# A change to a kernel

A Trainium2 kernel in raw Bass. Each change is traced through the code before it is run; then its result is given, and at the end why.

## The inputs

From the reference program:

~~~python
D_MODEL = 1024
BATCH = 1
SEQ = 256
DEPTH = 2
DEC_BATCH = 8
DEC_SEQ = 1
PAST_LEN = 1024
PAGE_SIZE = 128
CONV_W = D_MODEL // 4
CONV_K = 31
POOL_W = D_MODEL // 4
POOL_WINDOWS = (2, 4, 8, 16)
POOL_GROUPS = len(POOL_WINDOWS)
POOL_GW = POOL_W // POOL_GROUPS
POOL_BUF = max(POOL_WINDOWS) - 1
HEAD_DIM = 64
ATTN_W = D_MODEL - CONV_W - POOL_W
N_HEADS = ATTN_W // HEAD_DIM
N_KV_HEADS = 2
IDX_HEADS = 4
IDX_DIM = 64
INDEX_TOPK = 256
ROPE_THETA = 500000.0
ROPE_FRAC = 4
Q_BLOCK = 128
D_FF = 2816
D_MIX = CONV_W + POOL_W + ATTN_W
NORM_EPS = 1e-6
IN_SPLITS = (2 * CONV_W, POOL_W, ATTN_W, N_KV_HEADS * HEAD_DIM, N_KV_HEADS * HEAD_DIM,
             IDX_HEADS * IDX_DIM, IDX_DIM, IDX_HEADS)
D_IN = sum(IN_SPLITS)
kernel_name = 'hymba_conv_pool_dsa_decoder_step'
~~~

The reference program's inputs, by name, type and shape:

~~~text
x_prompt: float32 [1, 256, 1024]
x_sample: float32 [8, 1, 1024]
cache_k: float32 [2, 80, 128, 2, 64]
cache_v: float32 [2, 80, 128, 2, 64]
cache_kidx: float32 [2, 80, 128, 64]
state_conv: float32 [2, 8, 30, 256]
state_pool: float32 [2, 8, 15, 256]
page_table: int32 [8, 8]
ffn1_norm_pre: float32 [2, 1024]
ffn1_w_gate: float32 [2, 1024, 2816]
ffn1_w_up: float32 [2, 1024, 2816]
ffn1_w_down: float32 [2, 2816, 1024]
ffn1_norm_post: float32 [2, 1024]
mix_norm_pre: float32 [2, 1024]
w_in: float32 [2, 1024, 1860]
conv_dw: float32 [2, 31, 256]
conv_dw_bias: float32 [2, 256]
conv_ln_gain: float32 [2, 256]
conv_ln_bias: float32 [2, 256]
conv_pw: float32 [2, 256, 256]
pool_w: float32 [2, 4, 64, 64]
pool_scale: float32 [2, 256]
w_out: float32 [2, 1024, 1024]
mix_norm_post: float32 [2, 1024]
ffn2_norm_pre: float32 [2, 1024]
ffn2_w_gate: float32 [2, 1024, 2816]
ffn2_w_up: float32 [2, 1024, 2816]
ffn2_w_down: float32 [2, 2816, 1024]
ffn2_norm_post: float32 [2, 1024]
~~~

## The kernel

This version passes the check below. Parts that the changes do not touch are left out, as marked.

~~~python
from contextlib import ExitStack
import numpy as np
import concourse.bass as bass
from concourse import mybir
F32, F32R, I32 = mybir.dt.float32, mybir.dt.float32r, mybir.dt.int32
AL = mybir.AluOpType
ACT = mybir.ActivationFunctionType
AX = mybir.AxisListType
D, DFF, DEPTH = 1024, 2816, 2
NP, NB = 256, 8
NT = NP + NB
KD, KF = D // 128, DFF // 128
HD, NH, IH = 64, 8, 4
PAGE, NPG = 128, 8
PAST = PAGE * NPG
TOPK_P, TOPK_S = 64, 256
CK, PB = 31, 15
EPS = 1e-6
SCALE = HD ** -0.5
U_FFN = 3 * KF
N_IN, N_OUT = 16, 8
U_MIX = U_FFN
U_FFN2 = U_MIX + N_IN + N_OUT
UNITS = U_FFN2 + U_FFN
RAW, SPLIT, KV = 6, 3, 4
TAIL = 3
PRE1, POST1, PREM, POSTM, PRE2, POST2, PRE1N = (8 * i for i in range(7))
DW = 56
DWB, LNG, LNB, PSC = DW + 2 * CK, DW + 2 * CK + 2, DW + 2 * CK + 4, DW + 2 * CK + 6
NPAR = PSC + 2
C_ID, C_PERM, C_DUP, C_DUPP, C_SWAP, C_ONE = (128 * i for i in range(6))
C_COS = 768
C_SIN = C_COS + NT
C_CNT = C_SIN + NT
C_CA0 = C_CNT + 2 * NT
C_CA1 = C_CA0 + 128
C_WIM = C_CA1 + 256
C_WXM = C_WIM + 32
C_OWN = C_WXM + 128
NCONST = C_OWN + 128
SHIFTS = (27, 23, 19, 15, 11, 7, 3, 0)
NS = PAST + 1
BIG = 1e30
TAKEN = -2e38
SIGNALS = dict(
    w_hi=UNITS, w_lo=UNITS, unit_done=UNITS,
    gs=2 * KF, silu=2 * KF, us=2 * KF, mid=2 * KF, h_hi=2 * KF, h_lo=2 * KF,
    y_done=14, y_out=24, sq_post=24, mm_post=24, rms_post=3, y_new=24, h_new=24,
    x_hi=24, x_lo=24, sq_pre=24, mm_pre=24, rms_pre=3, rstd=3,
    chunk=15, perm=8, rope=8, wi_t=1, wi_mask=1, wi_x=1, wi_w=1, swap=1, lq=1,
    idx_p=4, idx_relu=4, v_t=1, v_nat=1, count=8, digit=8, conv_s=1, idx_d=1, idx_dr=1, idx_s=1, idx_x=1, pool_c=1,
    mask_p=1, mask_s=1, la=1,
    s_p=4, s_masked=4, p_exp=4, p_norm=4, p_t=8, p_tc=8, o_p=4, o_hi=4, o_lo=4,
    s_s=1, s_smax=1, p_sexp=1, p_snorm=1, p_st=1, p_stc=1, k_used=8, v_used=8, o_sc=1, o_st=1, o_ms=1,
    o_shi=1, o_slo=1, dg=1,
    tanh=2, glu=2, tap=CK, conv=CK, c_sum=1, c_cent=1, c_sq=1, c_var=1, c_rms=1, c_norm=1, c_silu=1,
    c_hi=1, c_lo=1, c_out=1, c_ohi=1, c_olo=1,
    pool_x=1, pool_y=1, pl_hi=1, pl_lo=1, pl_ohi=1, pl_olo=1,
    step=400, pstep=60, astep=40,
)
FIRST = dict(w_hi=3, w_lo=3, x_hi=8, x_lo=8, sq_pre=8, mm_pre=8, rms_pre=1, rstd=1,
             unit_done=1, gs=1, us=1, mid=1, h_lo=1)
def build(nc, xT, wts, par, cst, ptab, digits, kT, vC, kxT, scT, spT,
          yT, okT, ovT, okiT, ocP, ocS, opP, opS):
    ctx = ExitStack()
    with ctx:
        at = [nc.sbuf_base + 64 - nc.sbuf_base % 64]
        def place(name, shape, dt, where=at):
            n = 4 * int(np.prod(shape[1:]))
            t = nc.alloc_sbuf_tensor_at(name, shape, dt, offset=where[0])
            where[0] += -(-n // 32) * 32
            assert where[0] <= nc.sbuf_usable_end, (name, where[0])
            return t
        raw = place("raw", [128, RAW, 1024], F32)
        w_hi = place("w_hi", [128, SPLIT, 1024], F32R)
        w_lo = place("w_lo", [128, SPLIT, 1024], F32R)
        h = place("h", [128, KD, NT], F32)
        x_hi = place("x_hi", [128, KD, NT], F32R)
        y_at, vx_at = [at[0]], [at[0] - 4 * KD * NT]
        x_lo = place("x_lo", [128, KD, NT], F32R)
# ... lines 81 to 90 left out
        sq = place("sq", [128, KD, NT], F32)
# ... lines 92 to 96 left out
        rstd = place("rstd", [128, NT], F32)
        junk = place("junk", [128, 8], F32)
        pars = place("pars", [128, NPAR], F32)
# ... lines 100 to 106 left out
        LA = place("LA", [128, NB, 64], F32)
        LQ = place("LQ", [128, 4, 32], F32)
# ... lines 109 to 118 left out
        X = place("X", [128, NS], F32, s1)
# ... lines 120 to 131 left out
        Z = place("Z", [128, NS], F32)
# ... lines 133 to 167 left out
        PS = ctx.enter_context(nc.psum_tensor("PS", [128, 8, 512], F32))
        sem = {n: ctx.enter_context(nc.semaphore(n)) for n in SIGNALS}
        raw_full = [ctx.enter_context(nc.semaphore(f"raw_full{i}")) for i in range(RAW)]
        kv_full = [ctx.enter_context(nc.semaphore(f"kv_full{i}")) for i in range(KV)]
        result = ctx.enter_context(nc.semaphore("result"))
        vx_full = ctx.enter_context(nc.semaphore("vx_full"))
        vx_late = ctx.enter_context(nc.semaphore("vx_late"))
        setup, inputs, tables, pars_full, kx_full, state_full, stored = (
            ctx.enter_context(nc.semaphore(n))
# ... lines 177 to 179 left out
        ones = con[:, C_ONE:C_ONE + 128]
        def at_layer(L, name, k):
            return L * SIGNALS[name] + (k + FIRST.get(name, 0))
        ffn_loop = (KF - 1) // 3
        @block.sync
        def _(sp):
            def unit(n, i=0):
                if not isinstance(i, int) or n >= RAW:
                    sp.wait_ge(sem["w_hi"], i * RAW + (n - RAW + 1))
                    sp.wait_ge(sem["w_lo"], i * RAW + (n - RAW + 1))
                src = wts[n] if isinstance(i, int) else \
                    wts[bass.ds(i * RAW + n, 1)].rearrange("a p n -> p (a n)")
                sp.dma_start(raw[:, n % RAW, :], src).then_inc(raw_full[n % RAW], 16)
            def page(n):
                return sp.value_load(tab[0:1, n:n + 1] if isinstance(n, int) else tab[0:1, bass.ds(n, 1)], min_val=0, max_val=kT.shape[1] - 1)
            def cache(src, L, b, g, at):
                sp.dma_start(kv[:, b % KV, bass.ds(g * PAGE, PAGE)] if not isinstance(g, int) else
                             kv[:, b % KV, g * PAGE:g * PAGE + PAGE],
                             src[L, bass.ds(at, 1)].rearrange("b p n -> (b p) n")) \
                    .then_inc(kv_full[b % KV], 16)
            def batch(src, L, b, places, name, k):
                sp.wait_ge(sem[name], at_layer(L, name, k))
                for g in range(NPG):
                    cache(src, L, b, g, places[g])
            def first_values(L, b, places):
                for g in range(NPG):
                    sp.dma_start(vx[:, b, g * PAGE:g * PAGE + PAGE],
                                 vC[L, bass.ds(places[b][g], 1)].rearrange("b p n -> (b p) n")).then_inc(vx_full, 16)
            sp.dma_start(pars[:, :], par[0]).then_inc(inputs, 16)
            sp.dma_start(h[:, :, :], xT).then_inc(inputs, 16)
            sp.dma_start(con[:, C_ONE:C_COS], cst[:, C_ONE:C_COS]).then_inc(inputs, 16)
            for n in range(4):
                unit(n)
            sp.dma_start(con[:, 0:C_ONE], cst[:, 0:C_ONE]).then_inc(tables, 16)
            sp.dma_start(con[:, C_COS:], cst[:, C_COS:]).then_inc(tables, 16)
            sp.dma_start(tab[:, :], ptab).then_inc(tables, 16)
            sp.dma_start(radi[:, 0:len(SHIFTS)], digits).then_inc(tables, 16)
            for n in range(4, RAW):
                unit(n)
            sp.wait_ge(tables, 64)
            for L in range(DEPTH):
                n = L * UNITS + RAW
# ... lines 222 to 240 left out
                places = {b: [page(g + b * NPG) for g in range(NPG)] for b in (*range(KV, NB), 0, 1)}
                sp.wait_ge(sem["unit_done"], at_layer(L, "unit_done", U_MIX + N_IN - 1))
                first_values(L, 0, places)
                for b in range(KV, NB):
# ... lines 245 to 251 left out
                last = (L + 1) * UNITS + (RAW if L + 1 < DEPTH else TAIL)
                with sp.Fori(0, (last - n) // RAW) as i:
                    for j in range(RAW):
                        unit(n + j, i)
                for n in range(last - (last - n) % RAW, last):
                    unit(n)
            for d in range(KD):
                sp.wait_ge(sem["h_new"], at_layer(DEPTH - 1, "h_new", SIGNALS["h_new"] - KD + d + 1))
                sp.dma_start(yT[:, d, :], h[:, d, :]).then_inc(result, 16)
            sp.wait_ge(result, KD * 16)
        def raw_ready(e, L, u, i=0):
            e.wait_ge(raw_full[u % RAW], L * (16 * UNITS // RAW) + i * 16 + 16 * (u // RAW + 1))
        def split_free(e, L, u, i=0):
            e.wait_ge(sem["unit_done"], at_layer(L, "unit_done", i * RAW + (u - SPLIT + 1)))
        @block.scalar
        def _(act):
            def split(L, u, i=0, first=False):
                raw_ready(act, L, u, i)
                if not first:
                    split_free(act, L, u, i)
                act.activation(w_hi[:, u % SPLIT, :], raw[:, u % RAW, :], ACT.Copy).then_inc(sem["w_hi"], 1)
            def warm(i, func):
                act.activation(junk[:, i:i + 1], epsb[:, 0:1], func)
            def pre(L, k0, gain, u):
                for d in range(KD):
                    act.wait_ge(sem["h_new"], at_layer(L, "h_new", k0 + d + 1))
                    act.activation(x_hi[:, d, :], h[:, d, :], ACT.Copy,
                                   scale=pars[:, gain + d:gain + d + 1]).then_inc(sem["x_hi"], 1)
                    act.activation(sq[:, d, :], h[:, d, :], ACT.Square).then_inc(sem["sq_pre"], 1)
                split(L, u)
                act.wait_ge(sem["mm_pre"], at_layer(L, "mm_pre", k0 + KD))
                act.activation(rstd[:, :], PS[:, 7, 0:NT], ACT.Sqrt,
                               scale=1.0 / D, bias=epsb[:, 0:1]).then_inc(sem["rms_pre"], 1)
            def post(L, n, nxt):
                for d in range(KD):
                    if n == 1:
                        act.wait_ge(sem["unit_done"], at_layer(L, "unit_done", U_MIX + N_IN + d + 1))
                    elif d < KD - 1:
                        act.wait_ge(sem["y_done"], at_layer(L, "y_done", 7 * (n // 2) + d + 1))
                    else:
                        act.wait_ge(sem["unit_done"], at_layer(L, "unit_done", U_FFN if n == 0 else UNITS))
                    act.activation(y[:, d, :], PS[:, d, 0:NT], ACT.Copy).then_inc(sem["y_out"], 1)
                split(L, (U_FFN, U_FFN2, UNITS)[n] + 1)
                act.wait_ge(sem["mm_post"], at_layer(L, "mm_post", 8 * n + 8))
                four, at = (1, 0) if n == 1 else (4, 1)
                act.activation(rstd_post[:, :], PS[:, 0, 0:NT], ACT.Sqrt,
                               scale=four / D, bias=epsb[:, at:at + 1]).then_inc(sem["rms_post"], 1)
                pre(L, 8 * n, nxt, (U_FFN, U_FFN2, UNITS)[n] + 2)
                warm(1 + n, ACT.Tanh if n == 0 else ACT.Silu)
            def ffn(L, u0, f0):
                def silu(f, i=0):
                    act.wait_ge(sem["gs"], at_layer(L, "gs", i * 3 + (f0 + f + 1)))
                    act.activation(gs[:, f % 3, :], gs[:, f % 3, :], ACT.Silu).then_inc(sem["silu"], 1)
                def hi(f, k, i=0):
                    act.wait_ge(sem["mid"], at_layer(L, "mid", i * 3 + (f0 + f + 1)))
                    out = h_hi[:, k, :] if isinstance(k, int) else h_hi[:, bass.ds(k, 1), :]
                    act.activation(out, us[:, f % 3, :], ACT.Copy).then_inc(sem["h_hi"], 1)
                silu(0)
                split(L, u0 + 3)
                with act.Fori(0, ffn_loop) as i:
                    for f in range(1, 4):
                        split(L, u0 + 2 * f + 2, i)
                        silu(f, i)
                        split(L, u0 + 2 * f + 3, i)
                        hi(f - 1, i * 3 + (f - 1), i)
                split(L, u0 + 46)
                hi(KF - 1, KF - 1)
                split(L, u0 + 47)
                with act.Fori(0, 3) as i:
                    for k in range(48, 54):
                        split(L, u0 + k, i)
                warm(4 + f0 // KF, ACT.Sqrt)
                split(L, u0 + 66)
            def mixer(L):
                u0 = U_MIX
                taken = [0]
                def taps(n):
                    for k in range(taken[0], taken[0] + n):
                        if k == 0:
                            act.wait_ge(sem["glu"], at_layer(L, "glu", 2))
                        if k >= 2:
                            act.wait_ge(sem["conv"], at_layer(L, "conv", k - 1))
                        for c in range(2):
                            w = DW + CK * c + k
                            ins = act.activation((cv, cg)[k % 2][:, c, 0:NP], gp[:, c, k:k + NP], ACT.Copy,
                                                 scale=pars[:, w:w + 1])
                        ins.then_inc(sem["tap"], 1)
                    taken[0] += n
                def tanh(c):
                    act.wait_ge(sem["chunk"], at_layer(L, "chunk", 5 + 2 * c))
                    act.activation(cg[:, c, :], cg[:, c, :], ACT.Tanh, scale=0.5).then_inc(sem["tanh"], 1)
# ... lines 343 to 359 left out
                act.activation(X[:, 0:PAST], PS[:, 4:6, :].rearrange("p a b -> p (a b)"), ACT.Copy)
                act.activation(X[:, PAST:], PS[:, 6, 0:1], ACT.Copy).then_inc(sem["idx_x"], 1)
                for m in range(10, 12):
                    split(L, u0 + m)
# ... lines 364 to 375 left out
                def exps(j):
                    act.wait_ge(sem["s_masked"], at_layer(L, "s_masked", j + 1))
                    for a in range(2):
                        for b, (lo, hi) in enumerate(((0, 256), (256, 384))):
                            t = sp_[:, j % 2, a, lo:hi]
                            ins = act.activation(t, t, ACT.Exp, scale=SCALE,
                                                 bias=spm[:, j % 2, 2 * a + b:2 * a + b + 1],
                                                 accum_out=sps[:, j % 2, 2 * a + b:2 * a + b + 1])
                    ins.then_inc(sem["p_exp"], 1)
                exps(0)
                for j in range(4):
# ... lines 387 to 390 left out
                    for a in range(2):
                        act.wait_ge(sem["p_t"], at_layer(L, "p_t", 2 * j + a + 1))
                        if j:
                            act.wait_ge(sem["o_p"], at_layer(L, "o_p", j))
                        act.activation(pT[:, a, :], PS[:, (7, 0)[a], 0:384], ACT.Copy).then_inc(sem["p_tc"], 1)
                    act.wait_ge(sem["o_p"], at_layer(L, "o_p", j + 1))
                    act.activation(h_hi[:, 4 + j, 0:NP], PS[:, 1, 0:NP], ACT.Copy).then_inc(sem["o_hi"], 1)
                act.wait_ge(sem["c_cent"], at_layer(L, "c_cent", 1))
                act.activation(csq[:, :, :], cacc[:, :, :], ACT.Square).then_inc(sem["c_sq"], 1)
                act.wait_ge(sem["s_smax"], at_layer(L, "s_smax", 1))
                act.activation(psm[:, :], psm[:, :], ACT.Exp, scale=SCALE,
# ... lines 402 to 405 left out
                act.activation(pTs[:, :, :], PS[:, 7, :].rearrange(
                    "p (a b) -> p a b", a=NPG), ACT.Copy).then_inc(sem["p_stc"], 1)
                act.wait_ge(sem["c_norm"], at_layer(L, "c_norm", 1))
                for c in range(2):
# ... lines 410 to 412 left out
                act.wait_ge(sem["c_silu"], at_layer(L, "c_silu", 1))
                act.activation(cp_hi[:, :, :], cacc[:, :, :], ACT.Copy).then_inc(sem["c_hi"], 1)
                act.wait_ge(sem["pool_y"], at_layer(L, "pool_y", 1))
                act.activation(pl_hi[:, :, :], pw[:, :, :], ACT.Copy).then_inc(sem["pl_hi"], 1)
                act.wait_ge(sem["c_out"], at_layer(L, "c_out", 1))
                act.activation(h_hi[:, 0:2, :], PS[:, 4:6, 0:NT], ACT.Copy).then_inc(sem["c_ohi"], 1)
                act.wait_ge(sem["unit_done"], at_layer(L, "unit_done", u0 + N_IN))
                for c in range(2):
# ... lines 421 to 428 left out
                act.wait_ge(sem["o_ms"], at_layer(L, "o_ms", 1))
                act.activation(h_hi[:, 4:8, NP:], ms[:, :, :], ACT.Copy).then_inc(sem["o_shi"], 1)
                warm(0, ACT.Sqrt)
                for m in range(19, 25):
                    split(L, u0 + m)
            act.wait_ge(inputs, 48)
            act.wait_ge(setup, 1)
            for u in range(TAIL):
                act.wait_ge(raw_full[u], 16)
                act.activation(w_hi[:, u, :], raw[:, u, :], ACT.Copy).then_inc(sem["w_hi"], 1)
            for d in range(KD):
                act.activation(x_hi[:, d, :], h[:, d, :], ACT.Copy,
                               scale=pars[:, PRE1 + d:PRE1 + d + 1]).then_inc(sem["x_hi"], 1)
                act.activation(sq[:, d, :], h[:, d, :], ACT.Square).then_inc(sem["sq_pre"], 1)
            act.wait_ge(sem["mm_pre"], KD)
            act.activation(rstd[:, :], PS[:, 7, 0:NT], ACT.Sqrt, scale=1.0 / D,
                           bias=epsb[:, 0:1]).then_inc(sem["rms_pre"], 1)
            with act.Fori(0, DEPTH) as L:
                ffn(L, 0, 0)
# ... lines 448 to 453 left out
        def _(dve):
            tt, ts, stt = dve.tensor_tensor, dve.tensor_scalar, dve.scalar_tensor_tensor
            def split(L, u, i=0):
                raw_ready(dve, L, u, i)
                split_free(dve, L, u, i)
                dve.wait_ge(sem["w_hi"], L * UNITS + i * RAW + (u + 1))
                tt(w_lo[:, u % SPLIT, :], raw[:, u % RAW, :],
                    w_hi[:, u % SPLIT, :].bitcast(F32), AL.subtract).then_inc(sem["w_lo"], 1)
            def pre_lo(L, k, d, gain):
                dve.wait_ge(sem["x_hi"], at_layer(L, "x_hi", k + d + 1))
                stt(x_lo[:, d, :], h[:, d, :], pars[:, gain + d:gain + d + 1],
                    x_hi[:, d, :].bitcast(F32), AL.mult, AL.subtract).then_inc(sem["x_lo"], 1)
            steps = [0]
            def step(L, ins):
                steps[0] += 1
                ins.then_inc(sem["step"], 1)
                return steps[0]
            def after(L, k):
                dve.wait_ge(sem["step"], at_layer(L, "step", k))
            def post(L, n, gain, nxt):
                for d in range(KD):
                    dve.wait_ge(sem["y_out"], at_layer(L, "y_out", 8 * n + d + 1))
                    tt(sq[:, d, :], y[:, d, :], y[:, d, :], AL.mult).then_inc(sem["sq_post"], 1)
                split(L, (U_FFN, U_FFN2, UNITS)[n] + 1)
                dve.wait_ge(sem["rms_post"], at_layer(L, "rms_post", n + 1))
                after(L, step(L, dve.reciprocal(rstd_post[:, :], rstd_post[:, :])))
                for d in range(KD + 2):
                    if d < KD:
                        stt(y[:, d, :], y[:, d, :], pars[:, gain + d:gain + d + 1],
                            rstd_post[:, :], AL.mult, AL.mult).then_inc(sem["y_new"], 1)
                    if d > 1:
                        pre_lo(L, 8 * n, d - 2, nxt)
                split(L, (U_FFN, U_FFN2, UNITS)[n] + 2)
                dve.wait_ge(sem["rms_pre"], at_layer(L, "rms_pre", n + 1))
                dve.reciprocal(rstd[:, :], rstd[:, :]).then_inc(sem["rstd"], 1)
            def ffn(L, n, u0, f0):
                def gate(f, i=0):
                    dve.wait_ge(sem["unit_done"], at_layer(L, "unit_done", i * RAW + (u0 + 2 * f + 1)))
                    if not isinstance(i, int):
                        dve.wait_ge(sem["mid"], at_layer(L, "mid", i * 3 + (f0 + max(f - 2, 0))))
                    tt(gs[:, f % 3, :], PS[:, 2 * (f % 3), 0:NT], rstd[:, :], AL.mult).then_inc(sem["gs"], 1)
                def up(f, i=0):
                    dve.wait_ge(sem["unit_done"], at_layer(L, "unit_done", i * RAW + (u0 + 2 * f + 2)))
                    dve.wait_ge(sem["h_lo"], at_layer(L, "h_lo", i * 3 + (f0 + max(f - 2, 0))))
                    tt(us[:, f % 3, :], PS[:, 2 * (f % 3) + 1, 0:NT], rstd[:, :], AL.mult).then_inc(sem["us"], 1)
                def lo(f, k, i=0):
                    dve.wait_ge(sem["h_hi"], at_layer(L, "h_hi", i * 3 + (f0 + f + 1)))
                    if isinstance(k, int):
                        out, hi = h_lo[:, k, :], h_hi[:, k, :]
                    else:
                        out, hi = h_lo[:, bass.ds(k, 1), :], h_hi[:, bass.ds(k, 1), :]
                    tt(out, us[:, f % 3, :], hi.bitcast(F32), AL.subtract).then_inc(sem["h_lo"], 1)
                dve.wait_ge(sem["rstd"], at_layer(L, "rstd", n))
                gate(0)
                split(L, u0 + 3)
                up(0)
                with dve.Fori(0, ffn_loop) as i:
                    for f in range(1, 4):
                        split(L, u0 + 2 * f + 2, i)
                        gate(f, i)
                        split(L, u0 + 2 * f + 3, i)
                        lo(f - 1, i * 3 + (f - 1), i)
                        up(f, i)
                split(L, u0 + 46)
                lo(KF - 1, KF - 1)
                split(L, u0 + 47)
                with dve.Fori(0, 3) as i:
                    for k in range(48, 54):
                        split(L, u0 + k, i)
                split(L, u0 + 66)
            def mixer(L):
                u0 = U_MIX
                perms, ropes = [0], [0]
                def chunk(m, *outs):
                    dve.wait_ge(sem["unit_done"], at_layer(L, "unit_done", u0 + m + 1))
                    for n, (out, src, by) in enumerate(outs):
                        ins = stt(out, src, by[0], by[1], AL.mult, AL.mult)
                    ins.then_inc(sem["chunk"], 1)
                def plain(m, out):
                    chunk(m, (out, PS[:, 6 if m == 2 else m % 2, 0:NT], (1.0, rstd[:, :])))
                def rope(x, bank, own=None):
                    perms[0] += 1
                    dve.wait_ge(sem["perm"], at_layer(L, "perm", perms[0]))
                    tmp = rtmp[:, ropes[0] % 2, :]
                    if ropes[0] >= 2:
                        dve.wait_ge(sem["rope"], at_layer(L, "rope", ropes[0] - 1))
                    tt(tmp, PS[:, bank, 0:NT], con[:, C_SIN:C_SIN + NT], AL.mult)
                    b = step(L, tt(x, x if own is None else own, con[:, C_COS:C_COS + NT], AL.mult))
                    after(L, b)
                    ropes[0] += 1
                    tt(x, x, tmp, AL.add).then_inc(sem["rope"], 1)
                plain_cv = lambda m, c: chunk(m, (cv[:, c, :], PS[:, m % 2, 0:NT], (0.5, rstd[:, :])))
                def glu(c):
                    dve.wait_ge(sem["tanh"], at_layer(L, "tanh", c + 1))
                    if c == 0:
                        dve.wait_ge(state_full, L * 32 + 32)
                    stt(gp[:, c, CK - 1:], cg[:, c, 0:NP], 1.0, cv[:, c, 0:NP], AL.add, AL.mult)
                    stt(stc[:, c, :, CK - 1], cg[:, c, NP:], 1.0, cv[:, c, NP:], AL.add, AL.mult).then_inc(sem["glu"], 1)
                def add_heads(acc, r, c0, blk):
                    dve.wait_ge(sem["idx_relu"], at_layer(L, "idx_relu", 2 * blk + 2))
                    seen = con[:, c0:c0 + acc.shape[1]]
                    for hd in range(IH):
                        k = step(L, stt(acc[:, :], r[:, (hd % 2) * 2 + hd // 2, :],
                                        wi[:, 1 - blk, hd:hd + 1], seen, AL.mult, AL.add))
                        after(L, k)
                        seen = acc[:, :]
                def top8():
                    for work, top in ((wk1, best), (wk0, best0)):
                        dve.max(top[:, :], work[:, :])
                    dve.drain()
                    for work, top in ((wk1, best), (wk0, best0)):
                        dve.match_replace(work[:, :], top[:, :], work[:, :], TAKEN)
                    dve.drain()
# ... lines 567 to 569 left out
                def count_above_zero():
                    dve.wait_ge(sem["idx_x"], at_layer(L, "idx_x", 1))
                    dve.memset(prefix, 0)
                    return step(L, ts(Z[:, :], X[:, :], 0.0, 0.0, AL.is_ge, AL.add, accum_out=cnt))
                def signs(counted):
                    after(L, counted)
                    linked(ts(reach, cnt, float(TOPK_S), None, AL.is_ge))
                    ts(rank, reach, float(2 * TOPK_S - NS - 1), float(NS - TOPK_S + 1), AL.mult, AL.add)
                    linked(ts(sign, reach, 2.0, -1.0, AL.mult, AL.add))
                    linked(ts(Z[:, :], X[:, :], sign, None, AL.mult))
                def count(i):
                    if i == 0:
                        linked(tt(trial, prefix, radi[:, 0:1], AL.bitwise_or))
                    linked(ts(ties[:, :], Z[:, :], trial.bitcast(F32), 0.0, AL.is_ge, AL.add, accum_out=cnt))
                    tt(reach, cnt, rank, AL.is_ge).then_inc(sem["count"], 1)
                def digit(i):
                    dve.wait_ge(sem["digit"], at_layer(L, "digit", i + 1))
                    unit = 2.0 ** SHIFTS[i]
                    linked(ts(found, PS[:, 6, 448 + i:449 + i], unit if SHIFTS[i] else 0.5, -unit, AL.mult, AL.add))
                    if i < len(SHIFTS) - 1:
                        tt(trial, found, radi[:, i + 1:i + 2], AL.bitwise_or)
                    linked(tt(prefix, prefix, found, AL.bitwise_or))
                    if i < len(SHIFTS) - 1:
                        linked(tt(trial, trial, prefix, AL.bitwise_or))
                dve.wait_ge(tables, 64)
                dve.wait_ge(sem["rstd"], at_layer(L, "rstd", 1))
# ... lines 596 to 706 left out
                def masked(j):
                    dve.wait_ge(sem["s_p"], at_layer(L, "s_p", j + 1))
                    if j >= 2:
                        dve.wait_ge(sem["p_t"], at_layer(L, "p_t", 2 * j - 2))
                    s = sp_[:, j % 2, :, :]
                    linked(tt(s, PS[:, 2:4, 0:384], bias[:, :].unsqueeze(1).to_broadcast([128, 2, 384]), AL.add))
                    dve.tensor_reduce(spm[:, j % 2, 0:4:2], s[:, :, 0:256], AX.X, AL.max)
                    k = step(L, dve.tensor_reduce(spm[:, j % 2, 1:4:2], s[:, :, 256:384], AX.X, AL.max))
                    after(L, k)
                    ts(spm[:, j % 2, :], spm[:, j % 2, :], -SCALE, None, AL.mult).then_inc(sem["s_masked"], 1)
                def norm(j):
                    dve.wait_ge(sem["p_exp"], at_layer(L, "p_exp", j + 1))
                    after(L, step(L, dve.reciprocal(sps[:, j % 2, :], sps[:, j % 2, :])))
                    for b, (lo, hi) in enumerate(((0, 256), (256, 384))):
                        t = sp_[:, j % 2, :, lo:hi]
                        ins = tt(t, t, sps[:, j % 2, b:4:2].unsqueeze(2).to_broadcast([128, 2, hi - lo]), AL.mult)
                    ins.then_inc(sem["p_norm"], 1)
                def above():
                    digit(7)
                    linked(tt(thr, prefix.bitcast(F32), sign, AL.mult))
                    linked(ts(Z[:, :], X[:, :], thr, 0.0, AL.is_gt, AL.add, accum_out=cnt))
                    ts(room, cnt, -1.0, float(TOPK_S), AL.mult, AL.add)
                def equals():
                    linked(ts(equal[:, :], X[:, :], thr, None, AL.is_equal))
                    return step(L, dve.tensor_tensor_scan(ties[:, :], equal[:, :], equal[:, :], 0.0, AL.add, AL.bypass))
                def chosen(ranked):
                    after(L, ranked)
                    linked(stt(ties[:, :], ties[:, :], room, equal[:, :], AL.is_le, AL.mult))
                    return step(L, stt(Z[:, :], Z[:, :], -1.0, ties[:, :], AL.add, AL.add))
                def heads_out(j):
                    dve.wait_ge(sem["o_hi"], at_layer(L, "o_hi", j + 1))
                    tt(h_lo[:, 4 + j, 0:NP], PS[:, 1, 0:NP],
                        h_hi[:, 4 + j, 0:NP].bitcast(F32), AL.subtract).then_inc(sem["o_lo"], 1)
# ... lines 740 to 798 left out
                    split(L, u0 + m)
            for t, name in ((LA, "unit_done"), (LQ, "gs"), (gp, "us"), (pp, "mid"), (osb, "h_lo")):
                flat = t[:].rearrange("p a b -> p (a b)")
                dve.memset(flat, 0.0).then_inc(sem[name], 1)
            dve.memset(epsb[:, 0:1], EPS)
            dve.memset(epsb[:, 1:2], 4 * EPS).then_inc(setup, 1)
            dve.wait_ge(inputs, 48)
            for u in range(TAIL):
                dve.wait_ge(raw_full[u], 16)
                dve.wait_ge(sem["w_hi"], u + 1)
                tt(w_lo[:, u, :], raw[:, u, :], w_hi[:, u, :].bitcast(F32), AL.subtract).then_inc(sem["w_lo"], 1)
            for d in range(KD):
                dve.wait_ge(sem["x_hi"], d + 1)
                stt(x_lo[:, d, :], h[:, d, :], pars[:, PRE1 + d:PRE1 + d + 1],
                    x_hi[:, d, :].bitcast(F32), AL.mult, AL.subtract).then_inc(sem["x_lo"], 1)
            dve.wait_ge(sem["rms_pre"], 1)
            dve.reciprocal(rstd[:, :], rstd[:, :]).then_inc(sem["rstd"], 1)
            with dve.Fori(0, DEPTH) as L:
                ffn(L, 0, 0, 0)
# ... lines 818 to 822 left out
                dve.sem_inc(sem["step"], SIGNALS["step"] - steps[0])
        @block.tensor
        def _(pe):
            def three(out, w, cols, hi, lo, start, stop):
                pe.matmul(out, w_hi[:, w, cols], hi, start=start, stop=False)
                pe.matmul(out, w_hi[:, w, cols], lo, start=False, stop=False)
                return pe.matmul(out, w_lo[:, w, cols], hi, start=False, stop=stop)
            def split_ready(L, u, i=0):
                pe.wait_ge(sem["w_lo"], L * UNITS + i * RAW + (u + 1))
            def col(k):
                return slice(128 * k, 128 * k + 128)
            def rows_by_k(out, u, xh, xl, each=None):
                for k in range(KD):
                    if each is not None:
                        each(k)
                    ins = three(out, u % SPLIT, col(k), xh[:, k, :], xl[:, k, :], k == 0, k == KD - 1)
                return ins
            def post_sums(L, n):
                for d in range(KD):
                    pe.wait_ge(sem["sq_post"], at_layer(L, "sq_post", 8 * n + d + 1))
                    pe.matmul(PS[:, 0, 0:NT], ones, sq[:, d, :],
                              start=(d == 0), stop=(d == KD - 1)).then_inc(sem["mm_post"], 1)
            def pre_sum(L, n, d):
                pe.wait_ge(sem["sq_pre"], at_layer(L, "sq_pre", 8 * n + d + 1))
                pe.matmul(PS[:, 7, 0:NT], ones, sq[:, d, :],
                          start=(d == 0), stop=(d == KD - 1)).then_inc(sem["mm_pre"], 1)
            def first_units(L, n, u0):
                split_ready(L, u0 + 1)
                for d in range(KD):
                    pre_sum(L, n, d)
                    pe.wait_ge(sem["x_lo"], at_layer(L, "x_lo", 8 * n + d + 1))
                    for part in range(2):
                        ins = three(PS[:, part, 0:NT], (u0 + part) % SPLIT, col(d), x_hi[:, d, :], x_lo[:, d, :],
                                    d == 0, d == KD - 1)
                        if d == KD - 1:
                            ins.then_inc(sem["unit_done"], 1)
            def ffn(L, n, u0, f0):
                def gate_up(f, i=0):
                    for part in range(2):
                        u = u0 + 2 * f + part
                        split_ready(L, u, i)
                        pe.wait_ge(sem[("gs", "us")[part]], at_layer(L, ("gs", "us")[part], i * 3 + (f0 + max(f - 2, 0))))
                        ins = rows_by_k(PS[:, 2 * (f % 3) + part, 0:NT], u, x_hi, x_lo)
                        ins.then_inc(sem["unit_done"], 1)
                def down(k, at_k, i=0, order=range(KD), before={}, start=False, stop=False):
                    u = u0 + 2 * KF + k
                    split_ready(L, u, i)
                    pe.wait_ge(sem["h_lo"], at_layer(L, "h_lo", i * 6 + (f0 + k + 1)))
                    hi, lo = (t[:, at_k, :] if isinstance(at_k, int) else t[:, bass.ds(at_k, 1), :]
                              for t in (h_hi, h_lo))
                    for d in order:
                        if d in before:
                            pe.wait_ge(sem["us"], at_layer(L, "us", before[d]))
                        ins = three(PS[:, d, 0:NT], u % SPLIT, col(d), hi, lo, start, stop)
                        if stop and d < KD - 1:
                            ins.then_inc(sem["y_done"], 1)
                    ins.then_inc(sem["unit_done"], 1)
                first_units(L, n - 1, u0)
                with pe.Fori(0, ffn_loop) as i:
                    for f in range(1, 4):
                        gate_up(f, i)
                down(0, 0, order=(6, 7, 2, 3, 4, 5, 0, 1), start=True,
                     before={2: f0 + 20, 4: f0 + 21, 0: f0 + 22})
                with pe.Fori(0, 3) as i:
                    for k in range(1, 7):
                        down(k, i * 6 + k, i)
                for k in range(19, KF):
                    down(k, k, stop=(k == KF - 1))
            def mixer(L):
                u0 = U_MIX
                def unit(m, each=None):
                    split_ready(L, u0 + m)
                    if m > 2:
                        pe.wait_ge(sem["chunk"], at_layer(L, "chunk", m - 1))
                    rows_by_k(PS[:, 6 if m == 2 else m % 2, 0:NT], u0 + m, x_hi, x_lo, each).then_inc(sem["unit_done"], 1)
                def perm(m, x, bank, which=C_PERM):
                    pe.wait_ge(sem["chunk"], at_layer(L, "chunk", m + 1))
                    return pe.matmul(PS[:, bank, 0:NT], con[:, which:which + 128], x, start=True, stop=True)
                def digit(i):
                    pe.wait_ge(sem["count"], at_layer(L, "count", i + 1))
                    pe.matmul(PS[:, 6, 448 + i:449 + i], con[:, C_OWN:C_OWN + 128], rad[:, 1:2],
                              start=True, stop=True).then_inc(sem["digit"], 1)
                first_units(L, 0, u0)
                pe.wait_ge(tables, 64)
# ... lines 907 to 917 left out
                pe.wait_ge(sem["wi_mask"], at_layer(L, "wi_mask", 1))
                pe.matmul(PS[0:32, 2, 0:128], w4[:, :], con[:, C_ONE:C_ONE + 128], start=True, stop=True).then_inc(sem["wi_x"], 1)
                pe.wait_ge(sem["rope"], at_layer(L, "rope", 2))
                for c in range(2):
# ... lines 922 to 976 left out
                def keys(b):
                    if b == 0:
                        pe.wait_ge(sem["la"], at_layer(L, "la", 1))
                        pe.wait_ge(sem["idx_x"], at_layer(L, "idx_x", 1))
                    pe.wait_ge(kv_full[b % KV], L * 384 + 128 * (b // KV + 1))
                    for c in range(2):
                        ins = pe.matmul(PS[0:64, 4 + c, :], LA[:, b, :], kv[:, b % KV, 512 * c:512 * c + 512],
                                        start=(b == 0), stop=(b == NB - 1))
                    ins.then_inc(sem["k_used"], 1)
                def scores(j):
                    if j == 0:
                        pe.wait_ge(sem["rope"], at_layer(L, "rope", 8))
                    else:
                        pe.wait_ge(sem["s_masked"], at_layer(L, "s_masked", j))
                    for a in range(2):
                        rows = slice(64 * a, 64 * a + 64)
                        pe.matmul(PS[:, 2 + a, 0:256], aq[rows, j, 128:256], ak[rows, 0:256], start=True, stop=True)
                        ins = pe.matmul(PS[:, 2 + a, 256:384], aq[rows, j, 0:128], ak[rows, 0:128],
                                        start=True, stop=True)
                    ins.then_inc(sem["s_p"], 1)
# ... lines 997 to 1076 left out
                def half_out(o, first):
                    split_ready(L, u0 + N_IN + o)
                    for k in (range(4) if first else range(4, KD)):
                        ins = three(PS[:, o, 0:NT], (u0 + N_IN + o) % SPLIT, col(k), h_hi[:, k, :], h_lo[:, k, :],
                                    k == 0, k == KD - 1)
                    return ins
# ... lines 1083 to 1100 left out
                ffn(L, 0, 0, 0)
                post_sums(L, 0)
                mixer(L)
                post_sums(L, 1)
                ffn(L, 2, U_FFN2, KF)
                post_sums(L, 2)
            for d in range(KD):
                pe.wait_ge(sem["sq_pre"], DEPTH * SIGNALS["sq_pre"] + d + 1)
                pe.matmul(PS[:, 7, 0:NT], ones, sq[:, d, :],
                          start=(d == 0), stop=(d == KD - 1)).then_inc(sem["mm_pre"], 1)
        @block.gpsimd
        def _(pool):
            psteps = [0]
            def pstep(L, ins):
                psteps[0] += 1
                ins.then_inc(sem["pstep"], 1)
                pool.wait_ge(sem["pstep"], at_layer(L, "pstep", psteps[0]))
            def ffn(L, f0):
                def mid(f, i=0):
                    pool.wait_ge(sem["silu"], at_layer(L, "silu", i * 3 + (f0 + f + 1)))
                    pool.wait_ge(sem["us"], at_layer(L, "us", i * 3 + (f0 + f + 1)))
                    pool.tensor_tensor(us[:, f % 3, :], gs[:, f % 3, :], us[:, f % 3, :], AL.mult).then_inc(sem["mid"], 1)
                mid(0)
                with pool.Fori(0, ffn_loop) as i:
                    for f in range(1, 4):
                        mid(f, i)
            def add(L, n):
                for d in range(KD):
                    pool.wait_ge(sem["y_new"], at_layer(L, "y_new", 8 * n + d + 1))
                    pool.tensor_tensor(h[:, d, :], h[:, d, :], y[:, d, :], AL.add).then_inc(sem["h_new"], 1)
            pool.wait_ge(setup, 1)
            with pool.Fori(0, DEPTH) as L:
                pool.dma_start(stc[:, :, :, 0:CK - 1], scT[bass.ds(L, 1)].rearrange("a p c b k -> p (a c) b k")) \
                    .then_inc(state_full, 16)
                pool.dma_start(stp[:, :, :, 0:PB], spT[bass.ds(L, 1)].rearrange("a p c b k -> p (a c) b k")) \
# ... lines 1136 to 1144 left out
                for k in range(CK):
# ... lines 1146 to 1148 left out
                    other = total if k else pars[:, DWB:DWB + 2].unsqueeze(2).to_broadcast([128, 2, NP])
                    pool.tensor_tensor(total, (cv, cg)[k % 2][:, :, 0:NP], other, AL.add).then_inc(sem["conv"], 1)
                pool.wait_ge(sem["rope"], at_layer(L, "rope", 4))
                pool.dma_start(out(okT), ak[:, :]).then_inc(stored, 16)
# ... lines 1153 to 1179 left out
                add(L, 2)
                pool.wait_ge(sem["x_lo"], at_layer(L, "x_lo", 24))
                pool.dma_start(pars[:, :], par[bass.ds(L + 1, 1)].rearrange("a p n -> (a p) n")).then_inc(pars_full, 16)
                pool.wait_ge(pars_full, L * 16 + 16)
                pool.sem_inc(sem["pstep"], SIGNALS["pstep"] - psteps[0])
def _units(w):
    k, n = w.shape[0] // 128, w.shape[1] // 128
    return w.reshape(k, 128, n, 128).transpose(2, 1, 0, 3).reshape(n, 128, k * 128)
# ... lines 1188 to 1221 left out
def _digits():
    row = np.arange(128, dtype=np.int32) // NB
    return np.stack([row << s if s else row >> 1 for s in SHIFTS], axis=1).astype(np.int32)
def kernel(**inputs):
# ... lines 1226 to 1258 left out
        nxt = min(layer + 1, DEPTH - 1)
# ... lines 1260 to 1279 left out
    args = [nc.dram_tensor("in_" + n, v.shape, mybir.dt.from_np(v.dtype), kind="ExternalInput").ap()
            for n, v in arrays.items()]
    args += [nc.dram_tensor("out_" + n, s, F32, kind="ExternalOutput").ap() for n, s in outs.items()]
# ... lines 1283 to 1297 left out
~~~

## The check

Each version is built for the chip and then run in the instruction-level simulator with its race detector on. The run must end, and the outputs must be finite and agree with the reference within bounds. A version can fail by a data race, a semaphore race, a deadlock, NaN or inf, wrong values, a read of memory that it has not written, or a refusal by the build. The simulator fills memory that was never written with NaN and refuses most reads of bytes that still belong to an earlier tile.

## Change 1, to the kernel above

~~~diff
--- before.py
+++ after.py
@@ -40,12 +40,13 @@
 NCONST = C_OWN + 128
 SHIFTS = (27, 23, 19, 15, 11, 7, 3, 0)
 NS = PAST + 1
+ORDER = (0, 1, 7, 2, 3, 4, 5, 6)
 BIG = 1e30
 TAKEN = -2e38
 SIGNALS = dict(
     w_hi=UNITS, w_lo=UNITS, unit_done=UNITS,
     gs=2 * KF, silu=2 * KF, us=2 * KF, mid=2 * KF, h_hi=2 * KF, h_lo=2 * KF,
-    y_done=14, y_out=24, sq_post=24, mm_post=24, rms_post=3, y_new=24, h_new=24,
+    y_done=14, y_out=3, sq_post=24, y_sum=3, mm_post=3, rms_post=3, y_new=24, h_new=24,
     x_hi=24, x_lo=24, sq_pre=24, mm_pre=24, rms_pre=3, rstd=3,
     chunk=15, perm=8, rope=8, wi_t=1, wi_mask=1, wi_x=1, wi_w=1, swap=1, lq=1,
     idx_p=4, idx_relu=4, v_t=1, v_nat=1, count=8, digit=8, conv_s=1, idx_d=1, idx_dr=1, idx_s=1, idx_x=1, pool_c=1,
@@ -255,8 +256,8 @@
                         unit(n + j, i)
                 for n in range(last - (last - n) % RAW, last):
                     unit(n)
-            for d in range(KD):
-                sp.wait_ge(sem["h_new"], at_layer(DEPTH - 1, "h_new", SIGNALS["h_new"] - KD + d + 1))
+            for i, d in enumerate(ORDER):
+                sp.wait_ge(sem["h_new"], at_layer(DEPTH - 1, "h_new", SIGNALS["h_new"] - KD + i + 1))
                 sp.dma_start(yT[:, d, :], h[:, d, :]).then_inc(result, 16)
             sp.wait_ge(result, KD * 16)
         def raw_ready(e, L, u, i=0):
@@ -273,8 +274,8 @@
             def warm(i, func):
                 act.activation(junk[:, i:i + 1], epsb[:, 0:1], func)
             def pre(L, k0, gain, u):
-                for d in range(KD):
-                    act.wait_ge(sem["h_new"], at_layer(L, "h_new", k0 + d + 1))
+                for i, d in enumerate(ORDER):
+                    act.wait_ge(sem["h_new"], at_layer(L, "h_new", k0 + i + 1))
                     act.activation(x_hi[:, d, :], h[:, d, :], ACT.Copy,
                                    scale=pars[:, gain + d:gain + d + 1]).then_inc(sem["x_hi"], 1)
                     act.activation(sq[:, d, :], h[:, d, :], ACT.Square).then_inc(sem["sq_pre"], 1)
@@ -290,9 +291,11 @@
                         act.wait_ge(sem["y_done"], at_layer(L, "y_done", 7 * (n // 2) + d + 1))
                     else:
                         act.wait_ge(sem["unit_done"], at_layer(L, "unit_done", U_FFN if n == 0 else UNITS))
-                    act.activation(y[:, d, :], PS[:, d, 0:NT], ACT.Copy).then_inc(sem["y_out"], 1)
+                    if d == 0:
+                        act.activation(y[:, 0, :], PS[:, 0, 0:NT], ACT.Copy).then_inc(sem["y_out"], 1)
+                    act.activation(sq[:, d, :], PS[:, d, 0:NT], ACT.Square).then_inc(sem["sq_post"], 1)
                 split(L, (U_FFN, U_FFN2, UNITS)[n] + 1)
-                act.wait_ge(sem["mm_post"], at_layer(L, "mm_post", 8 * n + 8))
+                act.wait_ge(sem["mm_post"], at_layer(L, "mm_post", n + 1))
                 four, at = (1, 0) if n == 1 else (4, 1)
                 act.activation(rstd_post[:, :], PS[:, 0, 0:NT], ACT.Sqrt,
                                scale=four / D, bias=epsb[:, at:at + 1]).then_inc(sem["rms_post"], 1)
@@ -436,7 +439,7 @@
             for u in range(TAIL):
                 act.wait_ge(raw_full[u], 16)
                 act.activation(w_hi[:, u, :], raw[:, u, :], ACT.Copy).then_inc(sem["w_hi"], 1)
-            for d in range(KD):
+            for d in ORDER:
                 act.activation(x_hi[:, d, :], h[:, d, :], ACT.Copy,
                                scale=pars[:, PRE1 + d:PRE1 + d + 1]).then_inc(sem["x_hi"], 1)
                 act.activation(sq[:, d, :], h[:, d, :], ACT.Square).then_inc(sem["sq_pre"], 1)
@@ -459,8 +462,9 @@
                 dve.wait_ge(sem["w_hi"], L * UNITS + i * RAW + (u + 1))
                 tt(w_lo[:, u % SPLIT, :], raw[:, u % RAW, :],
                     w_hi[:, u % SPLIT, :].bitcast(F32), AL.subtract).then_inc(sem["w_lo"], 1)
-            def pre_lo(L, k, d, gain):
-                dve.wait_ge(sem["x_hi"], at_layer(L, "x_hi", k + d + 1))
+            def pre_lo(L, k, i, gain):
+                d = ORDER[i]
+                dve.wait_ge(sem["x_hi"], at_layer(L, "x_hi", k + i + 1))
                 stt(x_lo[:, d, :], h[:, d, :], pars[:, gain + d:gain + d + 1],
                     x_hi[:, d, :].bitcast(F32), AL.mult, AL.subtract).then_inc(sem["x_lo"], 1)
             steps = [0]
@@ -471,18 +475,23 @@
             def after(L, k):
                 dve.wait_ge(sem["step"], at_layer(L, "step", k))
             def post(L, n, gain, nxt):
-                for d in range(KD):
-                    dve.wait_ge(sem["y_out"], at_layer(L, "y_out", 8 * n + d + 1))
-                    tt(sq[:, d, :], y[:, d, :], y[:, d, :], AL.mult).then_inc(sem["sq_post"], 1)
+                total = y[:, KD - 1, :]
+                for d in range(1, KD):
+                    dve.wait_ge(sem["sq_post"], at_layer(L, "sq_post", 8 * n + d + 1))
+                    ins = tt(total, sq[:, 0, :] if d == 1 else total, sq[:, d, :], AL.add)
+                    if d < KD - 1:
+                        after(L, step(L, ins))
+                ins.then_inc(sem["y_sum"], 1)
                 split(L, (U_FFN, U_FFN2, UNITS)[n] + 1)
                 dve.wait_ge(sem["rms_post"], at_layer(L, "rms_post", n + 1))
                 after(L, step(L, dve.reciprocal(rstd_post[:, :], rstd_post[:, :])))
-                for d in range(KD + 2):
-                    if d < KD:
-                        stt(y[:, d, :], y[:, d, :], pars[:, gain + d:gain + d + 1],
+                for i in range(KD + 2):
+                    if i < KD:
+                        d = ORDER[i]
+                        stt(y[:, d, :], PS[:, d, 0:NT] if d else y[:, d, :], pars[:, gain + d:gain + d + 1],
                             rstd_post[:, :], AL.mult, AL.mult).then_inc(sem["y_new"], 1)
-                    if d > 1:
-                        pre_lo(L, 8 * n, d - 2, nxt)
+                    if i > 1:
+                        pre_lo(L, 8 * n, i - 2, nxt)
                 split(L, (U_FFN, U_FFN2, UNITS)[n] + 2)
                 dve.wait_ge(sem["rms_pre"], at_layer(L, "rms_pre", n + 1))
                 dve.reciprocal(rstd[:, :], rstd[:, :]).then_inc(sem["rstd"], 1)
@@ -807,8 +816,8 @@
                 dve.wait_ge(raw_full[u], 16)
                 dve.wait_ge(sem["w_hi"], u + 1)
                 tt(w_lo[:, u, :], raw[:, u, :], w_hi[:, u, :].bitcast(F32), AL.subtract).then_inc(sem["w_lo"], 1)
-            for d in range(KD):
-                dve.wait_ge(sem["x_hi"], d + 1)
+            for i, d in enumerate(ORDER):
+                dve.wait_ge(sem["x_hi"], i + 1)
                 stt(x_lo[:, d, :], h[:, d, :], pars[:, PRE1 + d:PRE1 + d + 1],
                     x_hi[:, d, :].bitcast(F32), AL.mult, AL.subtract).then_inc(sem["x_lo"], 1)
             dve.wait_ge(sem["rms_pre"], 1)
@@ -838,23 +847,22 @@
                     ins = three(out, u % SPLIT, col(k), xh[:, k, :], xl[:, k, :], k == 0, k == KD - 1)
                 return ins
             def post_sums(L, n):
-                for d in range(KD):
-                    pe.wait_ge(sem["sq_post"], at_layer(L, "sq_post", 8 * n + d + 1))
-                    pe.matmul(PS[:, 0, 0:NT], ones, sq[:, d, :],
-                              start=(d == 0), stop=(d == KD - 1)).then_inc(sem["mm_post"], 1)
-            def pre_sum(L, n, d):
-                pe.wait_ge(sem["sq_pre"], at_layer(L, "sq_pre", 8 * n + d + 1))
-                pe.matmul(PS[:, 7, 0:NT], ones, sq[:, d, :],
-                          start=(d == 0), stop=(d == KD - 1)).then_inc(sem["mm_pre"], 1)
+                pe.wait_ge(sem["y_out"], at_layer(L, "y_out", n + 1))
+                pe.wait_ge(sem["y_sum"], at_layer(L, "y_sum", n + 1))
+                pe.matmul(PS[:, 0, 0:NT], ones, y[:, KD - 1, :], start=True, stop=True).then_inc(sem["mm_post"], 1)
+            def pre_sum(L, n, i):
+                pe.wait_ge(sem["sq_pre"], at_layer(L, "sq_pre", 8 * n + i + 1))
+                pe.matmul(PS[:, 7, 0:NT], ones, sq[:, ORDER[i], :],
+                          start=(i == 0), stop=(i == KD - 1)).then_inc(sem["mm_pre"], 1)
             def first_units(L, n, u0):
                 split_ready(L, u0 + 1)
-                for d in range(KD):
-                    pre_sum(L, n, d)
-                    pe.wait_ge(sem["x_lo"], at_layer(L, "x_lo", 8 * n + d + 1))
+                for i, d in enumerate(ORDER):
+                    pre_sum(L, n, i)
+                    pe.wait_ge(sem["x_lo"], at_layer(L, "x_lo", 8 * n + i + 1))
                     for part in range(2):
                         ins = three(PS[:, part, 0:NT], (u0 + part) % SPLIT, col(d), x_hi[:, d, :], x_lo[:, d, :],
-                                    d == 0, d == KD - 1)
-                        if d == KD - 1:
+                                    i == 0, i == KD - 1)
+                        if i == KD - 1:
                             ins.then_inc(sem["unit_done"], 1)
             def ffn(L, n, u0, f0):
                 def gate_up(f, i=0):
@@ -1104,10 +1112,10 @@
                 post_sums(L, 1)
                 ffn(L, 2, U_FFN2, KF)
                 post_sums(L, 2)
-            for d in range(KD):
-                pe.wait_ge(sem["sq_pre"], DEPTH * SIGNALS["sq_pre"] + d + 1)
+            for i, d in enumerate(ORDER):
+                pe.wait_ge(sem["sq_pre"], DEPTH * SIGNALS["sq_pre"] + i + 1)
                 pe.matmul(PS[:, 7, 0:NT], ones, sq[:, d, :],
-                          start=(d == 0), stop=(d == KD - 1)).then_inc(sem["mm_pre"], 1)
+                          start=(i == 0), stop=(i == KD - 1)).then_inc(sem["mm_pre"], 1)
         @block.gpsimd
         def _(pool):
             psteps = [0]
@@ -1125,8 +1133,8 @@
                     for f in range(1, 4):
                         mid(f, i)
             def add(L, n):
-                for d in range(KD):
-                    pool.wait_ge(sem["y_new"], at_layer(L, "y_new", 8 * n + d + 1))
+                for i, d in enumerate(ORDER):
+                    pool.wait_ge(sem["y_new"], at_layer(L, "y_new", 8 * n + i + 1))
                     pool.tensor_tensor(h[:, d, :], h[:, d, :], y[:, d, :], AL.add).then_inc(sem["h_new"], 1)
             pool.wait_ge(setup, 1)
             with pool.Fori(0, DEPTH) as L:
~~~

### Trace

1. Hunks in order.
 - Constants: new `ORDER = (0, 1, 7, 2, 3, 4, 5, 6)`. `y_out` goes 24 to 3, `mm_post` 24 to 3, and `y_sum=3` is new.
 - sync: result stores of `h` follow ORDER on `h_new`.
 - scalar `pre`: ORDER over `x_hi`, `sq`, `h_new`.
 - scalar `post`: only `y[:, 0, :]` is copied out. Each bank d is squared from PSUM into `sq`, with `sq_post`. The `mm_post` count becomes n+1.
 - scalar and vector prologues: ORDER.
 - vector `pre_lo`: index i maps to d.
 - vector `post`: sums `sq` into `y[:, 7, :]` with `step` waits, signals `y_sum`, then scales straight from PS banks 1 to 7.
 - tensor `post_sums`: one matmul of `y[:, 7, :]` into bank 0. `pre_sum` and `first_units` follow ORDER, with banks 7, 0 and 1.
 - tensor tail and gpsimd `add`: ORDER.

2. Counts. ACT increments `sq_post` 8 times per post, so 24 per layer. `y_out`, `y_sum` and `mm_post` each rise once per post, 3 per layer. For L=1, n=2 the PE waits for `y_sum` >= 1*3+3 = 6, the sixth increment. ACT waits for `mm_post` >= 6 likewise. None of these names is in FIRST; `x_hi`, `x_lo` and `sq_pre` are, and their 8 prologue increments still occur over ORDER. Counts agree.

3. Is the running sum ordered? At d=1 DVE waits for `sq_post` 8n+2, so sq[0] and sq[1] are both written. Trips d=1..6 each do `after(L, step(L, ins))`, so every in-place read of `total` waits for the previous write. Trip d=7 carries `y_sum`. The `step` count grows by 6 per post, 18 in all, and `sem_inc(sem["step"], SIGNALS["step"] - steps[0])` absorbs it provided the total stays below 400. That total includes left-out lines of `mixer` and cannot be formed. The sum itself is sound.

4. Does the PE overwrite bank 0 too soon in `post_sums`? It waits for `y_out` n+1 (the copy of bank 0) and `y_sum`. The latter follows `sq_post` 8n+8, hence the Square of bank 0. DVE takes d=0 from `y[:, 0, :]`, not from PSUM. Closed by those two waits. The value is the ones matrix times the sum of squares over d, the same quantity as eight accumulated matmuls.

5. Is `y[:, 7, :]` reused safely? The PE reads it for `mm_post`, ACT waits for `mm_post` then gives `rms_post`, and DVE waits for `rms_post` before the scaling stt writes y[7]. The `y_at` placement starts where `x_lo` starts, so y may share its bytes; the y line itself is left out. If so, x_lo[7] is written by `pre_lo` with i=2, after `x_hi` 8n+3, which follows `h_new` 8n+3, which follows the Pool read of y[7]. The same index pairing holds for every i. The early write of `total` follows `sq_post` 8n+2, which follows a `y_done` or an output unit, later in PE order than the projections that read `x_lo`. Closed.

6. Is `sq` overwritten while read? ACT writes sq[d] in `post` after its own `mm_pre` wait in the earlier `pre`, so the PE reads are finished. In the next `pre`, ACT writes sq[0] after `h_new` 8n+1, which follows `y_new` 8n+1, later on DVE than the sums. Closed.

7. Operand legality of `stt(y[:, d, :], PS[:, d, 0:NT] if d else y[:, d, :], ...)`: one tensor input from PSUM, the other `rstd_post` in SBUF, a pointer scalar in SBUF. The Trainium skill's "PSUM — Partial Sum Buffer" allows at most one PSUM tensor input for VectorE. Legal. ACT Square from PSUM to SBUF is legal too.

8. Banks 1 to 7 now live until DVE reads them in the scaling loop. Who writes them next? In `first_units` the matmuls into banks 0 and 1 come after `pe.wait_ge(sem["x_lo"], ... 8 * n + i + 1)`. With i=0 that is the increment of `pre_lo` index 0, issued on DVE at trip i=2. By then DVE has issued trips 0 (y[0]), 1 (bank 1) and 2 (bank 7). ScalarE and VectorE queues are strict FIFO, and the PE write of bank 1 stands behind a later DVE instruction's completion.

9. Banks 2 to 6: `gate_up` for f=1 starts with banks 2 and 3, after `first_units` has waited for all eight `x_lo`. The `x_lo` with index 6 is issued at trip i=8, past the last PSUM read (bank 6 at i=7). The mixer's m=2 unit into bank 6 also comes after those waits. Closed.

10. Bank 7: the trip of `first_units` with i=0 calls `pre_sum(L, n, 0)` before its `x_lo` wait. That does `pe.wait_ge(sem["sq_pre"], 8n+1)` and then `pe.matmul(PS[:, 7, 0:NT], ones, sq[:, 0, :], start=True...)`. What does `sq_pre` 8n+1 imply? ACT increments it after waiting for `h_new` 8n+1. Pool increments that after `y_new` 8n+1. DVE increments that at trip i=0, the scaling of y[0]. The read of bank 7 is trip i=2, whose increment is `y_new` 8n+3.

11. Could another wait cover it? Before `pre_sum` the PE has `split_ready(L, u0 + 1)`. That is `w_lo` of the unit split in DVE `post` before the `rms_post` wait, hence before the scaling loop. `post_sums` waited for `y_sum`, earlier still. On ACT, `split` +1 and `mm_post` both precede trip 0, and `h_new` 8n+1 is its only wait before sq[0]. Pool waits only for `y_new` 8n+1. The `x_lo` wait that would cover trip i=2 stands one line after the matmul. So DVE's read of PS[:, 7] and the PE's write to PS[:, 7] have no edge between them.

12. Before the change `y[:, d, :]` was copied by ACT, and `sq_pre` came later on ACT, so bank 7 was free. The new direct read removed that protection. It occurs at n=0, before the mixer, at n=1, before the second `ffn`, and at n=2, before the next layer or the tail loop, which likewise waits only for `sq_pre`. The mean-time order may favour DVE: two short ops against a Pool add, two activations and a matmul. That is timing, not order. If the PE came first, `start=True` would overwrite y[7]. If both met, the skill's PSUM page calls it a bank collision, in the same bank and quadrants.

13. Remaining places: the later `pre_sum` calls i>=1 follow an `x_lo` wait and are covered. The SP stores use `h_new` 24-8+i+1 with ORDER, matching `add`. The `pars` reload still waits for `x_lo` 24 and comes after the stt reads. No wait cycle appears: DVE `pre_lo` 0 needs `y_new` 1, and the PE needs `y_sum`, which needs only ACT.

14. Weighing: sums, counts, reuse of y and sq, and banks 0 to 6 hold. The first `pre_sum` into bank 7 is unordered with DVE's read of the same bank at trip i=2, first in layer 0 after the first FFN. Values would probably still be right in the simulated timing, so the race detector is the likely first to object. Forecast: a data race on PSUM bank 7.

Verdict before the run: it fails with a data race (chance of passing: 17 in 100).

### Result

The version failed with a data race.

~~~text
PsumBankConflict: PSUM bank conflict (core 0): PE WRITE(PS) and the earlier DVE READ(PS) both use PSUM bank 7, partitions 0-31, and nothing orders them: the earlier instruction is DVE instruction #161 and engine PE is only synchronized with DVE instructions through #159.
Prior Instruction I-4570 : DVE TensorScalarPtr out=[dt.float32@y_55_set+1848:[[2112, 128], [1, 264]]] in=[dt.float32@PS_set+3584:[[4096, 128], [1, 264]], dt.float32@pars_65_set+15:[[126, 128], [1, 1]], dt.float32@rstd_post_62_set:[[264, 128], [1, 264]]] op0=AluOpType.mult reverse0=False op1=AluOpType.mult reverse1=False apply_transpose=False is_tensor_scalar_addr=False is_scalar_tensor_tensor=True is_tensor_tensor_scan=False negate_second_output=False  update:S[y_new]++1
Current Instruction I-6508 :  PE Matmult wait:S[sq_pre]>=R[PE_tmp_6505] out=[dt.float32@PS_set+3584:[[4096, 128], [1, 264]]] in=[dt.float32@sq_59_set:[[2112, 128], [1, 264]], dt.float32@con_66_set+640:[[2496, 128], [1, 128]]] start_tensor_calc=True stop_tensor_calc=False tile_size=(128, 128) tile_position=(0, 0)  update:S[mm_pre]++1
~~~

## Trying a fix

Steps 10 to 12 found it. DVE #161 reads `PS_set+3584`, 7 * 512, which is bank 7; `pars_65_set+15` is POST1 + 7, so n=0. The PE Matmult writes that bank after `sq_pre` alone, with DVE known only through #159. The tail loop repeats the slip.

~~~diff
--- before.py
+++ after.py
@@ -858,6 +858,6 @@
                 split_ready(L, u0 + 1)
                 for i, d in enumerate(ORDER):
+                    pe.wait_ge(sem["x_lo"], at_layer(L, "x_lo", 8 * n + i + 1))
                     pre_sum(L, n, i)
-                    pe.wait_ge(sem["x_lo"], at_layer(L, "x_lo", 8 * n + i + 1))
                     for part in range(2):
                         ins = three(PS[:, part, 0:NT], (u0 + part) % SPLIT, col(d), x_hi[:, d, :], x_lo[:, d, :],
@@ -1114,4 +1114,5 @@
                 post_sums(L, 2)
             for i, d in enumerate(ORDER):
+                pe.wait_ge(sem["x_lo"], DEPTH * SIGNALS["x_lo"] + i + 1)
                 pe.wait_ge(sem["sq_pre"], DEPTH * SIGNALS["sq_pre"] + i + 1)
                 pe.matmul(PS[:, 7, 0:NT], ones, sq[:, d, :],
~~~

The first `x_lo` increment of each `post` stands behind the bank 7 read on DVE, so both PE sites are ordered. The tail counts run from 49 to 56, matching 8 prologue and 48 loop increments. `pre_lo` never needs `mm_pre`, so no cycle forms. The remaining risk is a later fault hidden by this stop, such as left-out mixer tiles sharing bytes with `sq` or `y`, now written by other engines. A pass is more likely than not. Chance of passing: 80 in 100.

The patched version passed the check.

The pass confirms that `x_lo`, whose first increment in each `post` follows the bank 7 read on DVE, closes both PE sites. It does not test the tail hunk alone, and nothing was run on a chip. The patch cures the fault and keeps the whole change. It gives up the overlap of each `pre_sum` matmul with its own `pre_lo`; only the first trip of `first_units` needed the moved wait, and the tail needed only the first of its eight `x_lo` waits. The forecast's risk from left-out mixer tiles was a guess, and no such fault showed.

## Why change 1 failed

The deciding rule is in the message, and the Trainium skill's PSUM page agrees: two engines on one bank and quadrant need an order. In the kernel before the change ACT copied every bank to `y`, and the same engine's later `sq_pre` ordered PE behind those copies. Nothing enforces an order on a chip either. Overlap there is a collision, and PE first would destroy the projection; how often that happens is not run.

The trace in hindsight. The forecast before the run was right. Step 10 decided it by placing the bank 7 read at `y_new` 8n+3 against a PE wait that implies only 8n+1, and step 11 ruled out the other waits. Steps 3 and 5 rested partly on left-out lines, the `step` total and the placement of `y`, and said so. The patched version carries those parts unchanged and passes, which settles both doubts for the check. Step 12's view that the timing may favour DVE was a guess, and on a chip it is not run.

To carry over. When a consumer starts reading PSUM directly instead of an SBUF copy, find the next matmul into each bank and check that the waits before it imply that bank's own read, not merely the first read of the loop.
